# A change to a kernel

A Trainium2 kernel in Tile. Each change is traced through the code before it is run; then its result is given, and at the end why.

## The inputs

From the reference program:

~~~python
D_MODEL = 2048
BATCH = 1
SEQ = 256
DEPTH = 1
MEM_LEN = 256
CHUNK = 64
RET_HEADS = 4
RET_DK = 256
RET_DV = 256
GLA_HEADS = 4
GLA_DK = 128
GLA_DV = 256
GLA_LOWRANK = 16
GLA_TAU = 16.0
MIX_WIDTH = RET_HEADS * RET_DV + GLA_HEADS * GLA_DV
ROPE_BASE = 10000.0
MEM_HEADS = 4
MEM_HEAD_DIM = D_MODEL // MEM_HEADS
N_GROUPS = 4
EXPERTS_PER_GROUP = 8
N_EXPERTS = N_GROUPS * EXPERTS_PER_GROUP
EXPERT_FF = 512
FINE_TOP_K = 2
MOE_BLOCK = 128
LN_EPS = 1e-5
DEEPNORM_ALPHA = (2 * DEPTH) ** 0.25
DEEPNORM_BETA = (8 * DEPTH) ** -0.25
IN_SIZES = (RET_HEADS * RET_DK, RET_HEADS * RET_DK, RET_HEADS * RET_DV, RET_HEADS * RET_DV,
            GLA_HEADS * GLA_DK, GLA_HEADS * GLA_DK, GLA_HEADS * GLA_DV, GLA_HEADS * GLA_DV,
            GLA_LOWRANK)
IN_WIDTH = sum(IN_SIZES)
kernel_name = "hymba_retnet_gla_hmoe_deepnorm"
_drawn_inputs = setup_inputs
def setup_inputs(seed: int = 0) -> dict:
    key = jax.random.key(seed)
    ks = jax.random.split(key, 26)
    nrm = jax.random.normal
    L, D = DEPTH, D_MODEL
    offset = jax.random.randint(ks[2], (BATCH, 1), 0, 1024, dtype=jnp.int32)
    positions = offset + jnp.arange(SEQ, dtype=jnp.int32)[None, :]
    return {
        "x": nrm(ks[0], (BATCH, SEQ, D), jnp.float32),
        "mem": nrm(ks[1], (BATCH, MEM_LEN, D), jnp.float32),
        "positions": positions,
        "w_in": nrm(ks[3], (L, D, IN_WIDTH)) * D ** -0.5,
        "w_gla_a2": nrm(ks[4], (L, GLA_LOWRANK, GLA_HEADS * GLA_DK)) * GLA_LOWRANK ** -0.5,
        "b_gla_a": 0.1 * nrm(ks[5], (L, GLA_HEADS * GLA_DK)),
        "g_gla_norm": 1.0 + 0.02 * nrm(ks[6], (L, GLA_DV)),
        "w_mix_out": nrm(ks[7], (L, MIX_WIDTH, D)) * MIX_WIDTH ** -0.5 * DEEPNORM_BETA,
        "ln1_g": 1.0 + 0.02 * nrm(ks[8], (L, D)),
        "ln1_b": 0.02 * nrm(ks[9], (L, D)),
        "w_mq": nrm(ks[10], (L, D, D)) * D ** -0.5,
        "w_mk": nrm(ks[11], (L, D, D)) * D ** -0.5,
        "w_mv": nrm(ks[12], (L, D, D)) * D ** -0.5,
        "w_mo": nrm(ks[13], (L, D, D)) * D ** -0.5 * DEEPNORM_BETA,
        "ln2_g": 1.0 + 0.02 * nrm(ks[14], (L, D)),
        "ln2_b": 0.02 * nrm(ks[15], (L, D)),
        "w_route_group": nrm(ks[16], (L, D, N_GROUPS)) * D ** -0.5,
        "b_route_group": 0.01 * nrm(ks[17], (L, N_GROUPS)),
        "w_route_expert": nrm(ks[18], (L, D, N_EXPERTS)) * D ** -0.5,
        "b_route_expert": 0.01 * nrm(ks[19], (L, N_GROUPS, EXPERTS_PER_GROUP)),
        "w_exp_gate": nrm(ks[20], (L, N_EXPERTS, D, EXPERT_FF)) * D ** -0.5,
        "w_exp_up": nrm(ks[21], (L, N_EXPERTS, D, EXPERT_FF)) * D ** -0.5,
        "w_exp_down": nrm(ks[22], (L, N_EXPERTS, EXPERT_FF, D)) * EXPERT_FF ** -0.5 * DEEPNORM_BETA,
        "ln3_g": 1.0 + 0.02 * nrm(ks[23], (L, D)),
        "ln3_b": 0.02 * nrm(ks[24], (L, D)),
    }
def setup_inputs(seed=0):
    import zlib
    import numpy as np
    out = dict(_drawn_inputs(seed))
    spreads = {}
    factors = {'b_gla_a': 4.42,
     'g_gla_norm': 8.0,
     'b_route_group': 26.7,
     'b_route_expert': 13.577,
     'ln3_g': 8.314,
     'ln3_b': 8.186}
    for name, (base, spread) in spreads.items():
        noise = np.random.default_rng([zlib.crc32(name.encode()), seed]).standard_normal(out[name].shape)
        drawn = base * np.exp(spread * noise) if base else spread * noise
        out[name] = __import__('jax').numpy.asarray(drawn.astype(out[name].dtype))
    for name, factor in factors.items():
        out[name] = (out[name] * factor).astype(out[name].dtype)
    return out
~~~

## The kernel

This version passes the check below.

~~~python
import math
from contextlib import ExitStack
import numpy as np
import concourse.bass as bass
import concourse.tile as tile
from concourse import mybir
from concourse._compat import with_exitstack
F32 = mybir.dt.float32
F32R = mybir.dt.float32r
I32 = mybir.dt.int32
AF = mybir.ActivationFunctionType
OP = mybir.AluOpType
AX = mybir.AxisListType
PSUM = bass.MemoryType.PSUM
D = 2048
T = 256
EPS = 1e-5
ALPHA = 2.0 ** 0.25
NE = 32
FF = 512
CAP = 32
NU = 19
def bcast_rows(ap1d, n, off=0, parts=128):
    return bass.AP(tensor=ap1d.tensor, offset=ap1d.offset + off, ap=[[0, parts], [1, n]])
@with_exitstack
def layer(ctx: ExitStack, tc: tile.TileContext, a, out, dbg=None):
    nc = tc.nc
    pe, act, dve, pool, sp = nc.tensor, nc.scalar, nc.vector, nc.gpsimd, nc.sync
    cp = ctx.enter_context(tc.tile_pool(name="cp", bufs=1))
    up = ctx.enter_context(tc.tile_pool(name="up", bufs=NU))
    sm = ctx.enter_context(tc.tile_pool(name="sm", bufs=2))
    ps = ctx.enter_context(tc.tile_pool(name="ps", bufs=4, space=PSUM))
    ctx.enter_context(tc.manual_schedule())
    if dbg is None:
        dbg = lambda *_: None
    def unit(shape, dt=F32, name="u"):
        return up.tile(shape, dt, name=name, tag="u")
    def s1(name, shape=(128, T), dt=F32):
        return sm.tile(list(shape), dt, name=name, tag="s1", bufs=6)
    def s2(name, shape=(128, 2, T), dt=F32):
        return sm.tile(list(shape), dt, name=name, tag="s2", bufs=10)
    def acc_ps(shape=(128, 512)):
        return ps.tile(list(shape), F32, name="acc", tag="acc")
    def aux_ps(shape):
        return ps.tile(list(shape), F32, name="aux", tag="aux")
    mm = pe.matmul
    x2 = a["x"][0]
    mem2 = a["mem"][0]
    w_in = a["w_in"][0]
    w_mix, w_mq, w_mk, w_mv, w_mo = (a[n][0] for n in ("w_mix_out", "w_mq", "w_mk", "w_mv", "w_mo"))
    pieces, raws, splits = [], {}, {}
    state = dict(loaded=0, split=0, ahead=2)
    def dense_piece(w, c0, nk, ncol, k0):
        ap = w.rearrange("(k p) f -> p k f", p=128)[:, k0:k0 + nk, c0:c0 + ncol]
        def load():
            t = unit([128, nk, ncol], name="wr")
            sp.dma_start(out=t, in_=ap)
            return t
        pieces.append((load, nk, ncol))
        return len(pieces) - 1
    def ensure_load(n):
        while state["loaded"] < min(n, len(pieces)):
            i = state["loaded"]
            raws[i] = pieces[i][0]()
            state["loaded"] += 1
    def ensure_split(n):
        while state["split"] < min(n, state["ndense"]):
            i = state["split"]
            ensure_load(i + 1)
            _, nk, ncol = pieces[i]
            hi = unit([128, nk, ncol], F32R, name="wh")
            lo = unit([128, nk, ncol], F32R, name="wl")
            act.activation(hi, raws[i], AF.Copy)
            dve.tensor_tensor(lo, raws[i], hi.bitcast(F32), op=OP.subtract)
            splits[i] = (hi, lo)
            del raws[i]
            state["split"] += 1
    def get_split(i):
        ensure_split(i + 2)
        ensure_load(i + 2 + state["ahead"])
        return splits.pop(i)
    bgq = []
    flags = set()
    def need(f):
        while f not in flags:
            yield False
    def step():
        for g in list(bgq):
            try:
                if next(g) is not False:
                    return True
            except StopIteration:
                bgq.remove(g)
                return True
        return False
    def drain(gens=None):
        if gens is None:
            while bgq:
                assert step(), "background stuck"
        else:
            for g in gens:
                for r in g:
                    assert r is not False
    def l1_block(ids, xT, evac, nbg=2):
        accs = [acc_ps() for _ in range(2)]
        for q, i in enumerate(ids):
            hi, lo = get_split(i)
            for kc in range(4):
                xt = xT[q][:, kc]
                for t in range(2):
                    xh, xl = xt[:, 0, t * 128:(t + 1) * 128], xt[:, 1, t * 128:(t + 1) * 128]
                    mm(accs[t], xh, hi[:, kc], start=(q == 0 and kc == 0), stop=False)
                    mm(accs[t], xh, lo[:, kc], start=False, stop=False)
                    mm(accs[t], xl, hi[:, kc], start=False, stop=(q == 3 and kc == 3))
            for _ in range(nbg):
                step()
        evac(accs)
    def l2_block(ids, xT, evac, nbg=2):
        accs = [acc_ps() for _ in range(2)]
        for q, i in enumerate(ids):
            hi, lo = get_split(i)
            for kc in range(8):
                K = q * 8 + kc
                xt = xT[K // 4][:, K % 4]
                for f in range(2):
                    wh, wl = hi[:, kc, f * 128:(f + 1) * 128], lo[:, kc, f * 128:(f + 1) * 128]
                    if K < 15:
                        mm(accs[f].rearrange("p (a b) -> p a b", a=2), wh, xt, start=(K == 0), stop=False)
                        mm(accs[f][:, :T], wl, xt[:, 0], start=False, stop=False)
                    else:
                        mm(accs[f][:, :T], wl, xt[:, 0], start=False, stop=False)
                        mm(accs[f].rearrange("p (a b) -> p a b", a=2), wh, xt, start=False, stop=True)
            for _ in range(nbg):
                step()
        evac(accs)
    def l2_sum(dst, acc, scale=None):
        t = s1("l2t")
        if scale is None:
            act.activation(t, acc[:, T:], AF.Copy)
            dve.tensor_tensor(dst, acc[:, :T], t, op=OP.add)
        else:
            act.activation(t, acc[:, T:], AF.Copy, scale=scale)
            dve.scalar_tensor_tensor(dst, acc[:, :T], scale, t, op0=OP.mult, op1=OP.add)
    def l1_ids(w, c0):
        return [dense_piece(w, c0, 4, 512, 4 * q) for q in range(4)]
    def l2_ids(w, c0):
        return [dense_piece(w, c0, 8, 256, 8 * q) for q in range(2)]
    ident = cp.tile([128, 128], F32, name="ident")
    ij = cp.tile([128, T], F32, name="ij")
    pool.iota(ij, pattern=[[1, T]], base=0, channel_multiplier=-1, allow_small_or_imprecise_dtypes=True)
    dve.tensor_scalar(ident, ij[:, :128], 0.0, None, op0=OP.is_equal)
    xtok = [unit([128, D], name=f"xtok{t}") for t in range(2)]
    for t in range(2):
        for c in range(2):
            sp.dma_start(out=xtok[t][:, c * 1024:(c + 1) * 1024],
                         in_=x2[t * 128:(t + 1) * 128, c * 1024:(c + 1) * 1024])
    eps_t = cp.tile([128, 1], F32, name="eps_t")
    pool.memset(eps_t, EPS)
    ones = cp.tile([128, 128], F32, name="ones")
    pool.memset(ones, 1.0)
    RQ, RK, RV, RG, GQ, GK, GV, GG, GL = 0, 1024, 2048, 3072, 4096, 4608, 5120, 6144, 7168
    ids = {}
    for h in range(2):
        ids["gq", h] = l2_ids(w_in, GQ + 256 * h)
        ids["gk", h] = l2_ids(w_in, GK + 256 * h)
    for b in range(2):
        ids["gv", b] = l1_ids(w_in, GV + 512 * b)
    for b in range(2):
        ids["rv", b] = l1_ids(w_in, RV + 512 * b)
    for h in range(4):
        ids["rk", h] = l2_ids(w_in, RK + 256 * h)
        ids["rq", h] = l2_ids(w_in, RQ + 256 * h)
    for b in range(2):
        ids["rg", b] = l1_ids(w_in, RG + 512 * b)
    for b in range(2):
        ids["gg", b] = l1_ids(w_in, GG + 512 * b)
    NK1 = 3
    for b in range(NK1):
        ids["mk", b] = l2_ids(w_mk, 256 * b)
    for b in range(4):
        ids["mix", b] = l1_ids(w_mix, 512 * b)
    for b in range(NK1, 8):
        ids["mk", b] = l2_ids(w_mk, 256 * b)
    for b in range(4):
        ids["mv", b] = l1_ids(w_mv, 512 * b)
    for b in range(8):
        ids["mq", b] = l2_ids(w_mq, 256 * b)
    for b in range(4):
        ids["mo", b] = l1_ids(w_mo, 512 * b)
    state["ndense"] = len(pieces)
    def make_T(src, dst, affine=None, eng_alt=False):
        for q in range(8):
            p = aux_ps([128, 2, T])
            for k in range(2):
                kc = 2 * q + k
                for t in range(2):
                    pe.transpose(p[:, k, t * 128:(t + 1) * 128], src[t][:, kc * 128:(kc + 1) * 128], ident)
            d = dst[q // 2][:, (q % 2) * 2:(q % 2) * 2 + 2]
            if affine is None:
                act.activation(d[:, :, 0], p, AF.Copy)
                dve.tensor_tensor(d[:, :, 1], p, d[:, :, 0].bitcast(F32), op=OP.subtract)
            else:
                g, b = affine
                f = s2("fT")
                for k in range(2):
                    kc = 2 * q + k
                    dve.tensor_scalar(f[:, k], p[:, k], g[:, kc:kc + 1], b[:, kc:kc + 1], op0=OP.mult, op1=OP.add)
                act.activation(d[:, :, 0], f, AF.Copy)
                dve.tensor_tensor(d[:, :, 1], f, d[:, :, 0].bitcast(F32), op=OP.subtract)
            yield True
    def split_T(name):
        return [unit([128, 4, 2, T], F32R, name=f"{name}{i}") for i in range(4)]
    xT = split_T("xT")
    gen = make_T(xtok, xT)
    ensure_load(3)
    for _ in gen:
        pass
    ensure_split(2)
    pos_i = cp.tile([128, T], I32, name="pos_i")
    pool.dma_start(pos_i, bcast_rows(a["positions"][0], T))
    invf = cp.tile([128, 1], F32, name="invf")
    pool.dma_start(invf, a["inv_freq"])
    wgl = cp.tile([128, 16, 16], F32, name="wgl")
    pool.dma_start(wgl, w_in.rearrange("(k p) f -> p k f", p=128)[:, :, GL:GL + 16])
    wa2 = cp.tile([17, 512], F32, name="wa2")
    pool.dma_start(wa2[:16], a["w_gla_a2"][0])
    pool.dma_start(wa2[16:17], a["b_gla_a"])
    gnb = cp.tile([128, 256], F32, name="gnb")
    pool.dma_start(gnb, bcast_rows(a["g_gla_norm"][0], 256))
    lnr = cp.tile([32, 128], F32, name="lnr")
    pool.dma_start(lnr[0:16], a["ln1_g"].rearrange("l (k p) -> (l k) p", p=128))
    pool.dma_start(lnr[16:32], a["ln1_b"].rearrange("l (k p) -> (l k) p", p=128))
    ln2g = cp.tile([128, 16], F32, name="ln2g")
    pool.dma_start(ln2g, a["ln2_g"].rearrange("l (p k) -> (l p) k", k=16))
    ln2b = cp.tile([128, 16], F32, name="ln2b")
    pool.dma_start(ln2b, a["ln2_b"].rearrange("l (p k) -> (l p) k", k=16))
    wr = cp.tile([128, 16, 36], F32, name="wr")
    pool.dma_start(wr[:, :, 0:4], a["w_route_group"][0].rearrange("(p k) f -> p k f", k=16))
    pool.dma_start(wr[:, :, 4:36], a["w_route_expert"][0].rearrange("(p k) f -> p k f", k=16))
    br = cp.tile([128, 36], F32, name="br")
    pool.dma_start(br[:, 0:4], bcast_rows(a["b_route_group"][0], 4))
    pool.dma_start(br[:, 4:36], bcast_rows(a["b_route_expert"][0].rearrange("g e -> (g e)"), 32))
    glh = cp.tile([128, 16, 16], F32R, name="glh")
    gll = cp.tile([128, 16, 16], F32R, name="gll")
    act.activation(glh, wgl, AF.Copy)
    dve.tensor_tensor(gll, wgl, glh.bitcast(F32), op=OP.subtract)
    causal = cp.tile([128, T], F32, name="causal")
    ymask = cp.tile([128, 8, 128], mybir.dt.uint8, name="ymask")
    sincos = cp.tile([128, 2, T], F32, name="sincos")
    Dm = cp.tile([128, 4, 384], F32, name="Dm")
    def bg_consts():
        dve.tensor_scalar(causal, ij, 0.0, None, op0=OP.is_ge)
        ii = s1("ii", (128, 2, 128), I32)
        pool.iota(ii[:, 0], pattern=[[1, 128]], base=0, channel_multiplier=0)
        pool.iota(ii[:, 1], pattern=[[0, 128]], base=0, channel_multiplier=1)
        xo = s1("xo", (128, 128), I32)
        dve.tensor_tensor(xo, ii[:, 0], ii[:, 1], op=OP.bitwise_xor)
        xf = s1("xf", (128, 128))
        dve.tensor_copy(xf, xo)
        dve.tensor_tensor(xf, xf, causal[:, :128], op=OP.mult)
        dve.tensor_copy(ymask[:, 0], causal[:, :128])
        for l in range(7):
            dve.tensor_scalar(ymask[:, 1 + l], xf, float(2 ** l), None, op0=OP.is_ge)
        yield True
        ang = s1("ang")
        nn = s1("nn")
        dve.tensor_copy(ang, pos_i)
        dve.tensor_scalar(ang, ang, invf, None, op0=OP.mult)
        MAGIC = 12582912.0
        dve.tensor_scalar(nn, ang, float(np.float32(1.0 / (2 * math.pi))), MAGIC, op0=OP.mult, op1=OP.add)
        dve.tensor_scalar(nn, nn, MAGIC, None, op0=OP.subtract)
        c1 = 6.28125
        r = 2 * math.pi - c1
        c2 = float(np.float32(math.floor(r * 2 ** 21) / 2 ** 21))
        c3 = float(np.float32(r - c2))
        for c in (c1, c2, c3):
            dve.scalar_tensor_tensor(ang, nn, -c, ang, op0=OP.mult, op1=OP.add)
        yield True
        PI = 3.1415925
        cc = s1("cc")
        dve.tensor_scalar(cc, ang, math.pi / 2, None, op0=OP.add)
        dve.tensor_scalar(nn, cc, math.pi, -2 * math.pi, op0=OP.is_gt, op1=OP.mult)
        dve.tensor_tensor(cc, cc, nn, op=OP.add)
        dve.tensor_scalar(cc, cc, PI, -PI, op0=OP.min, op1=OP.max)
        dve.tensor_scalar(ang, ang, PI, -PI, op0=OP.min, op1=OP.max)
        act.activation(sincos[:, 0], cc, AF.Sin)
        act.activation(sincos[:, 1], ang, AF.Sin)
        yield True
        rel = s1("rel")
        dve.tensor_scalar(rel, ij, 0.0, None, op0=OP.max)
        for h in range(4):
            lg = float(np.log1p(-np.exp2(np.float32(-5.0 - h))).astype(np.float32))
            e = s1("dexp")
            act.activation(e, rel, AF.Exp, scale=lg)
            dve.scalar_tensor_tensor(Dm[:, h, :T], e, 0.0625, causal, op0=OP.mult, op1=OP.mult)
            dve.tensor_copy(Dm[:, h, T:], Dm[:, h, :128])
            if h % 2:
                yield True
        flags.add("consts")
        yield True
    gqk = unit([128, 2, 4, T], name="gqk")
    vt = [unit([128, D], name=f"vt{t}") for t in range(2)]
    mixed = [unit([128, D], name=f"mixed{t}") for t in range(2)]
    rstat = cp.tile([128, 2, 4, 2], F32, name="rstat")
    gss = cp.tile([128, 2, 4], F32, name="gss")
    rrs = cp.tile([128, 2, 8], F32, name="rrs")
    def bg_gla():
        yield from need("glr")
        yield from need("consts")
        pg = aux_ps([128, 2, 16])
        for t in range(2):
            for kc in range(16):
                xt = xT[kc // 4][:, kc % 4]
                xh, xl = xt[:, 0, t * 128:(t + 1) * 128], xt[:, 1, t * 128:(t + 1) * 128]
                mm(pg[:, t], xh, glh[:, kc], start=(kc == 0), stop=False)
                mm(pg[:, t], xh, gll[:, kc], start=False, stop=False)
                mm(pg[:, t], xl, glh[:, kc], start=False, stop=(kc == 15))
        glr = sm.tile([128, 2, 16], F32, name="glr", bufs=1)
        act.activation(glr, pg, AF.Copy)
        yield True
        pt = aux_ps([16, T])
        for t in range(2):
            pe.transpose(pt[:, t * 128:(t + 1) * 128], glr[:, t], ident)
        glrT = cp.tile([32, T], F32, name="glrT")
        pool.memset(glrT, 1.0)
        act.activation(glrT[:16], pt, AF.Copy)
        yield True
        lx = unit([128, 2, 2, 512], name="lx")
        la, ex = lx[:, 0], lx[:, 1]
        for t in range(2):
            pz = aux_ps([128, 512])
            mm(pz, glrT[:17, t * 128:(t + 1) * 128], wa2, start=True, stop=True)
            dve.tensor_scalar(la[:, t], pz, 0.0, None, op0=OP.min)
            act.activation(ex[:, t], pz, AF.Abs)
        yield True
        act.activation(ex, ex, AF.Exp, scale=-1.0)
        act.activation(ex, ex, AF.Ln, bias=1.0)
        dve.tensor_tensor(la, la, ex, op=OP.subtract)
        yield True
        gbE = unit([128, 2, 4, T], name="gbE")
        gb, E = gbE[:, 0], gbE[:, 1]
        for hp in range(2):
            pb = aux_ps([128, 2, T])
            for k in range(2):
                h = 2 * hp + k
                mm(pb[:, k], la[:, 0, h * 128:(h + 1) * 128], causal, start=True, stop=False)
                mm(pb[:, k, 128:], la[:, 1, h * 128:(h + 1) * 128], causal[:, :128], start=False, stop=True)
            act.activation(gb[:, 2 * hp:2 * hp + 2], pb, AF.Copy)
        yield True
        yield from need("gqk")
        dbg("gb", gb)
        gq, gk = gqk[:, 0], gqk[:, 1]
        Sa = unit([128, 3, 4, 128], name="Sa")
        S = [Sa[:, c] for c in range(3)]
        QK = [unit([128, 2, 4, T], name=f"QK{i}") for i in range(2)]
        QL = [t[:, 0] for t in QK]
        KL = [t[:, 1] for t in QK]
        levels = [1, 2, 4, 8, 16, 32, 64]
        def scores(qs, ks, mi):
            for c in range(2):
                p = aux_ps([128, 4, 128])
                for h in range(4):
                    mm(p[:, h], ks[:, h, c * 128:(c + 1) * 128], qs[:, h, c * 128:(c + 1) * 128],
                       start=True, stop=True)
                dve.copy_predicated(S[c], ymask[:, mi][:, None, :].to_broadcast([128, 4, 128]), p)
        def prep(li):
            l = levels[li]
            q, k = QL[li % 2], KL[li % 2]
            bv = gb.rearrange("p h (n two l) -> p (h n) two l", two=2, l=l)
            ev = E.rearrange("p h (n two l) -> p (h n) two l", two=2, l=l)
            n = 4 * T // (2 * l)
            ref = bv[:, :, 0, l - 1:l].to_broadcast([128, n, l])
            dve.tensor_tensor(ev[:, :, 0], ref, bv[:, :, 0], op=OP.subtract)
            dve.tensor_tensor(ev[:, :, 1], bv[:, :, 1], ref, op=OP.subtract)
            act.activation(E, E, AF.Exp, scale=1.0 / 16.0)
            if li < 2:
                dve.tensor_tensor(q, gq, E, op=OP.mult)
                dve.tensor_tensor(k, gk, E, op=OP.mult)
            else:
                v = lambda t: t.rearrange("p h (n two l) -> p (h n) two l", two=2, l=l)
                dve.tensor_tensor(v(q)[:, :, 1], v(gq)[:, :, 1], ev[:, :, 1], op=OP.mult)
                dve.tensor_tensor(v(k)[:, :, 0], v(gk)[:, :, 0], ev[:, :, 0], op=OP.mult)
        for c in range(3):
            pool.memset(S[c], 0.0)
        prep(0)
        yield True
        scores(gq, gk, 0)
        yield True
        for li in range(7):
            if li + 1 < 7:
                prep(li + 1)
            yield True
            scores(QL[li % 2], KL[li % 2], li + 1)
            yield True
        ref = gb[:, :, 127:128].to_broadcast([128, 4, 128])
        dve.tensor_tensor(E[:, :, :128], ref, gb[:, :, :128], op=OP.subtract)
        dve.tensor_tensor(E[:, :, 128:], gb[:, :, 128:], ref, op=OP.subtract)
        act.activation(E, E, AF.Exp, scale=1.0 / 16.0)
        dve.tensor_tensor(QL[0][:, :, 128:], gq[:, :, 128:], E[:, :, 128:], op=OP.mult)
        dve.tensor_tensor(KL[0][:, :, :128], gk[:, :, :128], E[:, :, :128], op=OP.mult)
        yield True
        p = aux_ps([128, 4, 128])
        for h in range(4):
            mm(p[:, h], KL[0][:, h, :128], QL[0][:, h, 128:], start=True, stop=True)
        act.activation(S[2], p, AF.Copy)
        yield True
        yield from need("gv")
        for hp in range(2):
            for t in range(2):
                po = aux_ps([128, 2, 256])
                for k in range(2):
                    h = 2 * hp + k
                    vs = slice(1024 + h * 256, 1024 + (h + 1) * 256)
                    if t == 0:
                        mm(po[:, k], S[0][:, h], vt[0][:, vs], start=True, stop=True)
                    else:
                        mm(po[:, k], S[2][:, h], vt[0][:, vs], start=True, stop=False)
                        mm(po[:, k], S[1][:, h], vt[1][:, vs], start=False, stop=True)
                for k in range(2):
                    h = 2 * hp + k
                    jk = s1("jk")
                    act.activation(jk, po[:, k], AF.Square, accum_out=gss[:, t, h:h + 1])
                dve.tensor_tensor(mixed[t][:, 1024 + hp * 512:1024 + (hp + 1) * 512].rearrange("p (a b) -> p a b", a=2),
                                  po, gnb[:, None, :].to_broadcast([128, 2, 256]), op=OP.mult)
                yield True
        g2 = sm.tile([128, 2, 4], F32, name="g2", bufs=1)
        act.activation(g2, gss, AF.Sqrt, bias=eps_t, scale=1.0 / 256.0)
        dve.reciprocal(rrs[:, :, 4:8], g2)
        flags.add("gla")
        yield True
    rot = {}
    def rotary(h, which):
        def evac(accs):
            t = s2("rt")
            for f in range(2):
                l2_sum(t[:, f], accs[f])
            u = s2("ru")
            w = s2("rw")
            dve.tensor_tensor(u, t, sincos[:, 0:1].to_broadcast([128, 2, T]), op=OP.mult)
            dve.tensor_tensor(w, t, sincos[:, 1:2].to_broadcast([128, 2, T]), op=OP.mult)
            r = s2("r" + which)
            dve.tensor_tensor(r[:, 0], u[:, 0], w[:, 1], op=OP.subtract)
            dve.tensor_tensor(r[:, 1], w[:, 0], u[:, 1], op=OP.add)
            rot[which, h] = r
            flags.add((which, h))
        return evac
    def bg_ret(h):
        yield from need(("q", h))
        q, k = rot["q", h], rot["k", h]
        p = aux_ps([128, 384])
        for d in range(2):
            mm(p[:, :T], k[:, d, :128], q[:, d], start=(d == 0), stop=(d == 1))
        for d in range(2):
            mm(p[:, T:], k[:, d, 128:], q[:, d, 128:], start=(d == 0), stop=(d == 1))
        s = s2("rS", (128, 384))
        dve.tensor_tensor(s, p, Dm[:, h], op=OP.mult)
        yield True
        vs = slice(h * 256, (h + 1) * 256)
        po = aux_ps([128, 2, 256])
        mm(po[:, 0], s[:, :128], vt[0][:, vs], start=True, stop=True)
        mm(po[:, 1], s[:, 128:256], vt[0][:, vs], start=True, stop=False)
        mm(po[:, 1], s[:, 256:], vt[1][:, vs], start=False, stop=True)
        for t in range(2):
            st = sm.tile([128, 6], F32, name="st", bufs=2)
            dve.bn_stats(st, po[:, t])
            dve.bn_aggr(rstat[:, t, h], st)
            act.activation(mixed[t][:, vs], po[:, t], AF.Copy)
        yield True
        if h == 3:
            r2 = sm.tile([128, 2, 4], F32, name="r2", bufs=1)
            act.activation(r2, rstat[:, :, :, 1], AF.Sqrt, bias=eps_t)
            dve.reciprocal(rrs[:, :, 0:4], r2)
            for t in range(2):
                for hh in range(4):
                    m = mixed[t][:, hh * 256:(hh + 1) * 256]
                    dve.tensor_scalar(m, m, rstat[:, t, hh, 0:1], rrs[:, t, hh:hh + 1],
                                      op0=OP.subtract, op1=OP.mult)
            flags.add("ret")
            yield True
    def ev_gqk(which, hp):
        def evac(accs):
            for f in range(2):
                h = 2 * hp + f
                l2_sum(gqk[:, which, h], accs[f], scale=128.0 ** -0.5 if which == 0 else None)
        return evac
    def ev_v(c0):
        def evac(accs):
            for t in range(2):
                act.activation(vt[t][:, c0:c0 + 512], accs[t], AF.Copy)
        return evac
    def ev_gate(c0, gla):
        def evac(accs):
            for t in range(2):
                g = s2("sg", (128, 512))
                act.activation(g, accs[t], AF.Silu)
                m = mixed[t][:, c0:c0 + 512]
                if not gla:
                    dve.tensor_tensor(m, m, g, op=OP.mult)
                else:
                    for k in range(2):
                        h = 4 + (c0 - 1024) // 256 + k
                        mk = m[:, k * 256:(k + 1) * 256]
                        dve.scalar_tensor_tensor(mk, mk, rrs[:, t, h:h + 1], g[:, k * 256:(k + 1) * 256],
                                                 op0=OP.mult, op1=OP.mult)
        return evac
    bgq.append(bg_consts())
    flags.add("glr")
    bgq.append(bg_gla())
    for h in range(4):
        bgq.append(bg_ret(h))
    for h in range(2):
        l2_block(ids["gq", h], xT, ev_gqk(0, h))
        l2_block(ids["gk", h], xT, ev_gqk(1, h))
    flags.add("gqk")
    for b in range(2):
        l1_block(ids["gv", b], xT, ev_v(1024 + 512 * b))
    flags.add("gv")
    for b in range(2):
        l1_block(ids["rv", b], xT, ev_v(512 * b))
    for h in range(4):
        l2_block(ids["rk", h], xT, rotary(h, "k"))
        l2_block(ids["rq", h], xT, rotary(h, "q"))
    drain()
    for b in range(2):
        l1_block(ids["rg", b], xT, ev_gate(512 * b, False))
    dbg("gla_raw", mixed[1])
    mtok = [unit([128, D], name=f"mtok{t}") for t in range(2)]
    for t in range(2):
        sp.dma_start(out=mtok[t], in_=mem2[t * 128:(t + 1) * 128])
    memT = split_T("memT")
    bgq.append(make_T(mtok, memT))
    for b in range(2):
        l1_block(ids["gg", b], xT, ev_gate(1024 + 512 * b, True))
    drain()
    dbg("mixed0", mixed[0])
    dbg("mixed1", mixed[1])
    mT = split_T("mT")
    bgq.append(make_T(mixed, mT))
    kT = [unit([128, 8, T], name=f"kT{i}") for i in range(2)]
    def ev_k(b):
        def evac(accs):
            for f in range(2):
                i = 2 * b + f
                l2_sum(kT[i // 8][:, i % 8], accs[f])
        return evac
    for b in range(NK1):
        l2_block(ids["mk", b], memT, ev_k(b))
    drain()
    h1 = [unit([128, D], name=f"h1_{t}") for t in range(2)]
    lnst = cp.tile([128, 2, 4, 6], F32, name="lnst")
    lnmv = cp.tile([128, 2, 2], F32, name="lnmv")
    lnrs = cp.tile([128, 2, 2], F32, name="lnrs")
    def load_res(b):
        xr = unit([128, 2, 1024], name="xr")
        sp.dma_start(out=xr, in_=x2.rearrange("(t p) d -> p t d", p=128)[:, :, 1024 * b:1024 * b + 1024])
        return xr
    def ev_mix(b, xr):
        def evac(accs):
            for t in range(2):
                d = h1[t][:, 512 * b:512 * b + 512]
                dve.scalar_tensor_tensor(d, xr[:, t, (b % 2) * 512:(b % 2) * 512 + 512], ALPHA, accs[t], op0=OP.mult, op1=OP.add)
                dve.bn_stats(lnst[:, t, b], d)
        return evac
    def ln_rstd():
        for t in range(2):
            dve.bn_aggr(lnmv[:, t], lnst[:, t].rearrange("p a b -> p (a b)"))
        act.activation(lnrs[:, :, 0], lnmv[:, :, 1], AF.Sqrt, bias=eps_t)
        dve.reciprocal(lnrs[:, :, 1], lnrs[:, :, 0])
    def normalize(h):
        ln_rstd()
        nb = sm.tile([128, 1], F32, name="nb", bufs=2)
        dve.scalar_tensor_tensor(nb, lnmv[:, 1, 0:1], -1.0, lnrs[:, 1, 1:2], op0=OP.mult, op1=OP.mult)
        act.activation(h[1], h[1], AF.Identity, scale=lnrs[:, 1, 1:2], bias=nb)
        dve.tensor_scalar(h[0], h[0], lnmv[:, 0, 0:1], lnrs[:, 0, 1:2], op0=OP.subtract, op1=OP.mult)
    for b in range(4):
        if b % 2 == 0:
            xr = load_res(b // 2)
        l1_block(ids["mix", b], mT, ev_mix(b, xr))
    pl = aux_ps([128, 32])
    pe.transpose(pl, lnr, ident[:32, :32])
    ln1T = cp.tile([128, 32], F32, name="ln1T")
    act.activation(ln1T, pl, AF.Copy)
    normalize(h1)
    h1T = split_T("h1T")
    bgq.append(make_T(h1, h1T, affine=(ln1T[:, 0:16], ln1T[:, 16:32])))
    vm = [unit([128, D], name=f"vm{t}") for t in range(2)]
    def ev_vm(b):
        def evac(accs):
            for t in range(2):
                act.activation(vm[t][:, 512 * b:512 * b + 512], accs[t], AF.Copy)
        return evac
    for b in range(NK1, 8):
        l2_block(ids["mk", b], memT, ev_k(b))
    drain()
    def bg_affine(h, g1, b1, scale=None):
        gt = unit([128, D], name="lng")
        bt = unit([128, D], name="lnb")
        sp.dma_start(out=gt, in_=bcast_rows(g1, D))
        sp.dma_start(out=bt, in_=bcast_rows(b1, D))
        yield True
        for t in range(2):
            for c in range(2):
                s = slice(c * 1024, (c + 1) * 1024)
                pool.tensor_tensor(h[t][:, s], h[t][:, s], gt[:, s], op=OP.mult)
                yield True
                pool.tensor_tensor(h[t][:, s], h[t][:, s], bt[:, s], op=OP.add)
                yield True
    for b in range(4):
        l1_block(ids["mv", b], memT, ev_vm(b))
    bgq.append(bg_affine(h1, a["ln1_g"][0], a["ln1_b"][0]))
    oT = split_T("oT")
    ISC = 512.0 ** -0.5
    qTs = {}
    def ev_q(b):
        h, half = divmod(b, 2)
        def evac(accs):
            if half == 0:
                qTs[h] = unit([128, 4, T], name="qT")
            for f in range(2):
                l2_sum(qTs[h][:, 2 * half + f], accs[f])
        return evac
    def bg_att(h):
        q = qTs[h]
        p = aux_ps([128, 2, T])
        for t in range(2):
            for f in range(4):
                i = 4 * h + f
                mm(p[:, t], q[:, f, t * 128:(t + 1) * 128], kT[i // 8][:, i % 8], start=(f == 0), stop=(f == 3))
        mx = sm.tile([128, 4, 2], F32, name="mx", bufs=2)
        dve.tensor_reduce(mx[:, 0], p, axis=AX.X, op=OP.max)
        dve.tensor_scalar(mx[:, 1], mx[:, 0], -ISC, None, op0=OP.mult)
        pr = s2("pr")
        for t in range(2):
            act.activation(pr[:, t], p[:, t], AF.Exp, bias=mx[:, 1, t:t + 1], scale=ISC,
                           accum_out=mx[:, 2, t:t + 1])
        dve.reciprocal(mx[:, 3], mx[:, 2])
        for t in range(2):
            dve.tensor_scalar(pr[:, t], pr[:, t], mx[:, 3, t:t + 1], None, op0=OP.mult)
        yield True
        pp = aux_ps([128, 2, T])
        for m in range(2):
            for t in range(2):
                pe.transpose(pp[:, m, t * 128:(t + 1) * 128], pr[:, t, m * 128:(m + 1) * 128], ident)
        pT = s2("pT")
        act.activation(pT, pp, AF.Copy)
        yield True
        for fp in range(2):
            po = aux_ps([128, 2, T])
            for k in range(2):
                i = 4 * h + 2 * fp + k
                for m in range(2):
                    mm(po[:, k], vm[m][:, i * 128:(i + 1) * 128], pT[:, m], start=(m == 0), stop=(m == 1))
            d = oT[h][:, 2 * fp:2 * fp + 2]
            act.activation(d[:, :, 0], po, AF.Copy)
            dve.tensor_tensor(d[:, :, 1], po, d[:, :, 0].bitcast(F32), op=OP.subtract)
            yield True
    for b in range(8):
        l2_block(ids["mq", b], h1T, ev_q(b))
        if b % 2:
            bgq.append(bg_att(b // 2))
    drain()
    h2 = [unit([128, D], name=f"h2_{t}") for t in range(2)]
    def ev_mo(b):
        def evac(accs):
            for t in range(2):
                d = h2[t][:, 512 * b:512 * b + 512]
                dve.scalar_tensor_tensor(d, h1[t][:, 512 * b:512 * b + 512], ALPHA, accs[t],
                                         op0=OP.mult, op1=OP.add)
                dve.bn_stats(lnst[:, t, b], d)
        return evac
    wg, wu, wd = a["w_exp_gate"][0], a["w_exp_up"][0], a["w_exp_down"][0]
    eids = {}
    def gu_piece(e, q):
        def load():
            t = unit([128, 2, 2, FF], name="gu")
            for s, w in ((0, wg), (1, wu)):
                sp.dma_start(out=t[:, :, s], in_=w[e].rearrange("(p k) f -> p k f", k=16)[:, 2 * q:2 * q + 2])
            return t
        pieces.append((load, 0, 0))
        return len(pieces) - 1
    def dn_piece(e, k):
        def load():
            t = unit([128, D], name="dn")
            sp.dma_start(out=t, in_=wd[e][k * 128:(k + 1) * 128])
            return t
        pieces.append((load, 0, 0))
        return len(pieces) - 1
    for e in range(NE):
        eids[e] = [gu_piece(e, q) for q in range(8)], [dn_piece(e, k) for k in range(4)]
    for b in range(4):
        l1_block(ids["mo", b], oT, ev_mo(b))
    ensure_load(state["ndense"] + 10)
    dbg("h1", h1[1])
    normalize(h2)
    dbg("n2", h2[0])
    hT = [unit([128, 8, T], name=f"hT{i}") for i in range(2)]
    for q in range(8):
        p = aux_ps([128, 2, T])
        for k in range(2):
            kc = 2 * q + k
            for t in range(2):
                pe.transpose(p[:, k, t * 128:(t + 1) * 128], h2[t][:, kc::16], ident)
        for k in range(2):
            kc = 2 * q + k
            d = hT[kc // 8][:, kc % 8]
            if k:
                act.activation(d, p[:, k], AF.Identity, scale=ln2g[:, kc:kc + 1], bias=ln2b[:, kc:kc + 1])
            else:
                dve.tensor_scalar(d, p[:, k], ln2g[:, kc:kc + 1], ln2b[:, kc:kc + 1], op0=OP.mult, op1=OP.add)
    pr_ = [aux_ps([128, 36]) for _ in range(2)]
    for kc in range(16):
        for t in range(2):
            mm(pr_[t], hT[kc // 8][:, kc % 8, t * 128:(t + 1) * 128], wr[:, kc], start=(kc == 0), stop=(kc == 15))
    rt = ctx.enter_context(tc.tile_pool(name="rt", bufs=1))
    def r(shape, name):
        return rt.tile([128] + shape, F32, name=name)
    desc = r([8], "desc")
    pool.iota(desc, pattern=[[-1, 8]], base=8, channel_multiplier=0, allow_small_or_imprecise_dtypes=True)
    io1 = r([CAP], "io1")
    pool.iota(io1, pattern=[[1, CAP]], base=1, channel_multiplier=0, allow_small_or_imprecise_dtypes=True)
    ustr = r([128], "ustr")
    dve.tensor_scalar(ustr, ij[:, :128], 0.0, None, op0=OP.is_gt)
    lg = r([2, 36], "lg")
    for t in range(2):
        dve.tensor_tensor(lg[:, t], pr_[t], br, op=OP.add)
    dbg("lg", lg)
    def bc(ap, shape):
        return ap.to_broadcast([128] + shape)
    def softmax(dst, src, n, nm):
        m, s = r([2, 1], nm + "m"), r([2, 1], nm + "s")
        dve.tensor_reduce(m, src, axis=AX.X, op=OP.max)
        dve.tensor_tensor(dst, src, bc(m, [2, n]), op=OP.subtract)
        act.activation(dst, dst, AF.Exp)
        dve.tensor_reduce(s, dst, axis=AX.X, op=OP.add)
        dve.reciprocal(s, s)
        dve.tensor_tensor(dst, dst, bc(s, [2, n]), op=OP.mult)
    def first_max(oh, p, n, nm):
        m, k = r([2, 1], nm + "x"), r([2, 1], nm + "k")
        dve.tensor_reduce(m, p, axis=AX.X, op=OP.max)
        dve.tensor_tensor(oh, p, bc(m, [2, n]), op=OP.is_equal)
        dve.tensor_tensor(oh, oh, bc(desc[:, None, :n], [2, n]), op=OP.mult)
        dve.tensor_reduce(k, oh, axis=AX.X, op=OP.max)
        dve.tensor_tensor(oh, oh, bc(k, [2, n]), op=OP.is_equal)
        return m
    pgr, oh4 = r([2, 4], "pgr"), r([2, 4], "oh4")
    softmax(pgr, lg[:, :, 0:4], 4, "g")
    psel = first_max(oh4, pgr, 4, "g")
    fsel4, fsel = r([2, 8, 4], "fsel4"), r([2, 8], "fsel")
    dve.tensor_tensor(fsel4, lg[:, :, 4:36].rearrange("p t (g e) -> p t e g", g=4),
                      bc(oh4[:, :, None, :], [2, 8, 4]), op=OP.mult)
    dve.tensor_reduce(fsel, fsel4, axis=AX.X, op=OP.add)
    p8, o1, o2 = r([2, 8], "p8"), r([2, 8], "o1"), r([2, 8], "o2")
    softmax(p8, fsel, 8, "f")
    m1 = first_max(o1, p8, 8, "f1")
    p8b = r([2, 8], "p8b")
    dve.scalar_tensor_tensor(p8b, o1, -2.0, p8, op0=OP.mult, op1=OP.add)
    m2 = first_max(o2, p8b, 8, "f2")
    A = r([2, NE], "A")
    a8 = r([2, 8], "a8")
    dve.tensor_tensor(a8, o1, o2, op=OP.add)
    A4 = A.rearrange("p t (g e) -> p t g e", g=4)
    for t in range(2):
        dve.tensor_tensor(A4[:, t], bc(oh4[:, t, :, None], [4, 8]), bc(a8[:, t, None, :], [4, 8]), op=OP.mult)
    prk = aux_ps([128, 2, NE])
    mm(prk[:, 0], ustr, A[:, 0], start=True, stop=True)
    mm(prk[:, 1], ones, A[:, 0], start=True, stop=False)
    mm(prk[:, 1], ustr, A[:, 1], start=False, stop=True)
    rk1 = r([2, NE], "rk1")
    dve.scalar_tensor_tensor(rk1, prk, 1.0, A, op0=OP.add, op1=OP.mult)
    dbg("rk1", rk1)
    P = unit([128, 2, NE, CAP], name="P")
    def onehot(e0, e1):
        for t in range(2):
            dve.tensor_tensor(P[:, t, e0:e1], bc(io1[:, None, :], [e1 - e0, CAP]),
                              bc(rk1[:, t, e0:e1, None], [e1 - e0, CAP]), op=OP.is_equal)
    GB = 4
    NB = NE // GB
    xe = {}
    def gather(b, evals=2):
        t_ = unit([128, 16, GB * CAP], name="xe")
        for q in range(4):
            p = aux_ps([128, 4, GB * CAP])
            for k in range(4):
                kc = 4 * q + k
                for t in range(2):
                    mm(p[:, k], h2[t][:, kc::16], P[:, t, b * GB:(b + 1) * GB],
                       start=(t == 0), stop=(t == 1))
            for k in range(4):
                kc = 4 * q + k
                if k % 2:
                    act.activation(t_[:, kc], p[:, k], AF.Identity, scale=ln2g[:, kc:kc + 1], bias=ln2b[:, kc:kc + 1])
                else:
                    dve.tensor_scalar(t_[:, kc], p[:, k], ln2g[:, kc:kc + 1], ln2b[:, kc:kc + 1],
                                      op0=OP.mult, op1=OP.add)
            yield True
        xe[b] = t_
    onehot(0, GB)
    for _ in gather(0):
        pass
    onehot(GB, NE)
    W = r([2, NE], "W")
    den, w8, w8b = r([2, 1], "den"), r([2, 8], "w8"), r([2, 8], "w8b")
    dve.tensor_tensor(den, m1, m2, op=OP.add)
    dve.reciprocal(den, den)
    dve.tensor_tensor(den, den, psel, op=OP.mult)
    dve.tensor_tensor(m1, m1, den, op=OP.mult)
    dve.tensor_tensor(m2, m2, den, op=OP.mult)
    dve.tensor_tensor(w8, o1, bc(m1, [2, 8]), op=OP.mult)
    dve.tensor_tensor(w8b, o2, bc(m2, [2, 8]), op=OP.mult)
    dve.tensor_tensor(w8, w8, w8b, op=OP.add)
    W4 = W.rearrange("p t (g e) -> p t g e", g=4)
    for t in range(2):
        dve.tensor_tensor(W4[:, t], bc(oh4[:, t, :, None], [4, 8]), bc(w8[:, t, None, :], [4, 8]), op=OP.mult)
    dbg("W", W)
    GT = unit([128, NB, T], name="GT")
    def bg_gt():
        Pg = unit([128, 2, NE, CAP], name="Pg")
        for t in range(2):
            dve.tensor_tensor(Pg[:, t], P[:, t], bc(W[:, t, :, None], [NE, CAP]), op=OP.mult)
        yield True
        for g in range(0, NB, 2):
            p = aux_ps([128, 2, T])
            for k in range(2):
                for t in range(2):
                    pe.transpose(p[:, k, t * 128:(t + 1) * 128],
                                 Pg[:, t, (g + k) * 4:(g + k + 1) * 4], ident)
            act.activation(GT[:, g:g + 2], p, AF.Copy)
            yield True
    fo = [unit([128, D], name=f"fo{t}") for t in range(2)]
    def bg_resid():
        gt = unit([128, D], name="lng")
        bt = unit([128, D], name="lnb")
        sp.dma_start(out=gt, in_=bcast_rows(a["ln2_g"][0], D))
        sp.dma_start(out=bt, in_=bcast_rows(a["ln2_b"][0], D))
        yield True
        for t in range(2):
            dve.scalar_tensor_tensor(fo[t], h2[t], ALPHA, gt, op0=OP.mult, op1=OP.mult)
            yield True
            dve.scalar_tensor_tensor(fo[t], bt, ALPHA, fo[t], op0=OP.mult, op1=OP.add)
            yield True
    bgq.append(bg_gt())
    bgq.append(bg_resid())
    state["ahead"] = 10
    ys = {}
    def get_raw(i):
        ensure_load(i + state["ahead"])
        return raws.pop(i)
    def combine(g):
        y = ys.pop(g)
        last = g == NB - 1
        for t in range(2):
            for c in range(4):
                p = aux_ps([128, 512])
                mm(p, GT[:, g, t * 128:(t + 1) * 128], y[:, c * 512:(c + 1) * 512], start=True, stop=True)
                d = fo[t][:, c * 512:(c + 1) * 512]
                dve.tensor_tensor(d, d, p, op=OP.add)
                if last:
                    dve.bn_stats(lnst[:, t, c], d)
                if c % 2 and not last:
                    yield True
    for e in range(NE):
        b, s = divmod(e, GB)
        if s == 1 and b + 1 < NB:
            bgq.append(gather(b + 1))
        gu_ids, dn_ids = eids[e]
        pg = acc_ps([128, 256])
        for q in range(8):
            w = get_raw(gu_ids[q])
            for k in range(2):
                kc = 2 * q + k
                for j in range(4):
                    mm(pg[32 * j:32 * j + 32].rearrange("p (a b) -> p a b", a=2),
                       xe[b][:, kc, s * CAP:(s + 1) * CAP], w[:, k, :, 128 * j:128 * j + 128],
                       start=(kc == 0), stop=(kc == 15))
            step()
        sg = sm.tile([128, 128], F32, name="esg", tag="e", bufs=6)
        act.activation(sg, pg[:, :128], AF.Silu)
        hh = sm.tile([128, 128], F32, name="ehh", tag="e", bufs=6)
        dve.tensor_tensor(hh, pg[:, 128:], sg, op=OP.mult)
        step()
        pt = aux_ps([128, 128])
        pe.transpose(pt, hh, ident)
        hht = sm.tile([128, 128], F32, name="eht", tag="e", bufs=6)
        act.activation(hht, pt, AF.Copy)
        py = acc_ps()
        for k in range(4):
            w = get_raw(dn_ids[k])
            for j in range(4):
                mm(py[32 * j:32 * j + 32], hht[:, 32 * k:32 * k + 32], w[:, 512 * j:512 * j + 512],
                   start=(k == 0), stop=(k == 3))
        if s == 0:
            ys[b] = unit([128, D], name="ys")
        for j in range(4):
            src, dst = py[32 * j:32 * j + 32], ys[b][32 * s:32 * s + 32, 512 * j:512 * j + 512]
            if j % 2:
                act.activation(dst, src, AF.Copy)
            else:
                dve.tensor_copy(dst, src)
        if s == GB - 1:
            bgq.append(combine(b))
        if e == NE - 1:
            g3 = unit([128, D], name="g3")
            b3 = unit([128, D], name="b3")
            sp.dma_start(out=g3, in_=bcast_rows(a["ln3_g"][0], D))
            sp.dma_start(out=b3, in_=bcast_rows(a["ln3_b"][0], D))
    drain()
    ln_rstd()
    for c in range(4):
        for t in range(2):
            d = fo[t][:, c * 512:(c + 1) * 512]
            sl = slice(c * 512, (c + 1) * 512)
            dve.scalar_tensor_tensor(d, d, lnmv[:, t, 0:1], g3[:, sl], op0=OP.subtract, op1=OP.mult)
            dve.scalar_tensor_tensor(d, d, lnrs[:, t, 1:2], b3[:, sl], op0=OP.mult, op1=OP.add)
            sp.dma_start(out=out[0, t * 128:(t + 1) * 128, sl], in_=d)
_INS = ["x", "mem", "positions", "w_in", "w_gla_a2", "b_gla_a", "g_gla_norm", "w_mix_out", "ln1_g", "ln1_b",
        "w_mq", "w_mk", "w_mv", "w_mo", "ln2_g", "ln2_b", "w_route_group", "b_route_group", "w_route_expert",
        "b_route_expert", "w_exp_gate", "w_exp_up", "w_exp_down", "ln3_g", "ln3_b"]
def _consts():
    half = 128
    f = np.float32(10000.0) ** (-np.arange(half, dtype=np.float32) / np.float32(half))
    return {"inv_freq": f.astype(np.float32).reshape(128, 1)}
def kernel(**inputs):
    import concourse.bacc as bacc
    from concourse.bass_utils import run_bass_kernel_spmd
    nc = bacc.Bacc("TRN2", target_bir_lowering=False, num_devices=1)
    arrays, aps = {}, {}
    feed = {n: np.ascontiguousarray(inputs[n]) for n in _INS}
    feed.update(_consts())
    for n, v in feed.items():
        arrays[f"in_{n}"] = v
        aps[n] = nc.dram_tensor(f"in_{n}", v.shape, mybir.dt.from_np(v.dtype), kind="ExternalInput").ap()
    out = nc.dram_tensor("out_0", (1, T, D), F32, kind="ExternalOutput").ap()
    with tile.TileContext(nc) as tc:
        layer(tc, aps, out)
    r = run_bass_kernel_spmd(nc, [arrays], core_ids=[0])
    return r.results[0]["out_0"]
~~~

## The check

Each version is built for the chip and then run in the instruction-level simulator with its race detector on. The run must end, and the outputs must be finite and agree with the reference within bounds. A version can fail by a data race, a semaphore race, a deadlock, NaN or inf, wrong values, a read of memory that it has not written, or a refusal by the build. The simulator fills memory that was never written with NaN and refuses most reads of bytes that still belong to an earlier tile. Tile gives a tile its slot at its first write; tiles of one tag take their slots in the order in which the code first writes them, while other ready work may be reordered; a deadlock over slots is found when the kernel is built.

## Change 1, to the kernel above

~~~diff
--- before.py
+++ after.py
@@ -4,6 +4,7 @@
 import concourse.bass as bass
 import concourse.tile as tile
 from concourse import mybir
+from concourse.bass import ds
 from concourse._compat import with_exitstack
 F32 = mybir.dt.float32
 F32R = mybir.dt.float32r
@@ -19,6 +20,8 @@
 NE = 32
 FF = 512
 CAP = 32
+FIRST = 16
+OV_AT = 31
 NU = 19
 def bcast_rows(ap1d, n, off=0, parts=128):
     return bass.AP(tensor=ap1d.tensor, offset=ap1d.offset + off, ap=[[0, parts], [1, n]])
@@ -38,7 +41,7 @@
     def s1(name, shape=(128, T), dt=F32):
         return sm.tile(list(shape), dt, name=name, tag="s1", bufs=6)
     def s2(name, shape=(128, 2, T), dt=F32):
-        return sm.tile(list(shape), dt, name=name, tag="s2", bufs=10)
+        return sm.tile(list(shape), dt, name=name, tag="s2", bufs=9)
     def acc_ps(shape=(128, 512)):
         return ps.tile(list(shape), F32, name="acc", tag="acc")
     def aux_ps(shape):
@@ -718,6 +721,8 @@
     pool.iota(desc, pattern=[[-1, 8]], base=8, channel_multiplier=0, allow_small_or_imprecise_dtypes=True)
     io1 = r([CAP], "io1")
     pool.iota(io1, pattern=[[1, CAP]], base=1, channel_multiplier=0, allow_small_or_imprecise_dtypes=True)
+    if FIRST < CAP:
+        pool.memset(io1[:, FIRST:], -1.0)
     ustr = r([128], "ustr")
     dve.tensor_scalar(ustr, ij[:, :128], 0.0, None, op0=OP.is_gt)
     lg = r([2, 36], "lg")
@@ -813,6 +818,90 @@
         dve.tensor_tensor(W4[:, t], bc(oh4[:, t, :, None], [4, 8]), bc(w8[:, t, None, :], [4, 8]), op=OP.mult)
     dbg("W", W)
     GT = unit([128, NB, T], name="GT")
+    pct = aux_ps([128, NE])
+    mm(pct, ones, A[:, 0], start=True, stop=False)
+    mm(pct, ones, A[:, 1], start=False, stop=True)
+    cmx, thr, nov = r([1], "cmx"), r([8], "thr"), r([1], "nov")
+    dve.tensor_reduce(cmx, pct, axis=AX.X, op=OP.max)
+    pool.iota(thr, pattern=[[CAP, 8]], base=FIRST, channel_multiplier=0, allow_small_or_imprecise_dtypes=True)
+    dve.tensor_scalar(thr, thr, cmx, None, op0=OP.is_lt)
+    dve.tensor_reduce(nov, thr, axis=AX.X, op=OP.add)
+    nit = rt.tile([128, 1], I32, name="nit")
+    dve.tensor_scalar(nit, nov, float(NE), None, op0=OP.mult)
+    cur = r([2], "cur")
+    pool.memset(cur[:, 0:1], 0.0)
+    pool.memset(cur[:, 1:2], float(FIRST))
+    ioe = r([NE], "ioe")
+    pool.iota(ioe, pattern=[[1, NE]], base=0, channel_multiplier=0, allow_small_or_imprecise_dtypes=True)
+    def overflow():
+        n = nc.values_load(nit[0:1, 0:1], min_val=0, max_val=8 * NE,
+                           skip_runtime_bounds_check_because="a sum of eight comparisons times NE")
+        with tc.For_i(0, n, 1) as i:
+            e = i % NE
+            sel, rs, ws, ge = r([NE], "osel"), r([2, 1], "ors"), r([2, 1], "ows"), r([1], "oge")
+            jk = r([2, NE], "ojk")
+            dve.tensor_scalar(sel, ioe, cur[:, 0:1], None, op0=OP.is_equal)
+            for dst, src in ((rs, rk1), (ws, W)):
+                dve.tensor_tensor(jk, src, bc(sel[:, None, :], [2, NE]), op=OP.mult)
+                dve.tensor_reduce(dst, jk, axis=AX.X, op=OP.add)
+            dve.tensor_scalar(rs, rs, cur[:, 1:2], None, op0=OP.subtract)
+            oP, oG = r([2, CAP], "oP"), r([2, CAP], "oG")
+            for t in range(2):
+                dve.tensor_scalar(oP[:, t], ov1, rs[:, t], None, op0=OP.is_equal)
+                dve.tensor_scalar(oG[:, t], oP[:, t], ws[:, t], None, op0=OP.mult)
+            dve.tensor_scalar(cur[:, 0:1], cur[:, 0:1], 1.0, None, op0=OP.add)
+            dve.tensor_scalar(ge, cur[:, 0:1], float(NE), None, op0=OP.is_ge)
+            for k, v in ((0, -float(NE)), (1, float(CAP))):
+                dve.scalar_tensor_tensor(cur[:, k:k + 1], ge, v, cur[:, k:k + 1], op0=OP.mult, op1=OP.add)
+            px = aux_ps([128, 16, CAP])
+            for kc in range(16):
+                for t in range(2):
+                    mm(px[:, kc], h2[t][:, kc::16], oP[:, t], start=(t == 0), stop=(t == 1))
+            ox = s2("ox", (128, 16, CAP))
+            for kc in range(16):
+                dve.tensor_scalar(ox[:, kc], px[:, kc], ln2g[:, kc:kc + 1], ln2b[:, kc:kc + 1],
+                                  op0=OP.mult, op1=OP.add)
+            pt = aux_ps([CAP, T])
+            for t in range(2):
+                pe.transpose(pt[:, t * 128:(t + 1) * 128], oG[:, t], ident)
+            oGT = s1("oGT", (CAP, T))
+            act.activation(oGT, pt, AF.Copy)
+            pg = acc_ps([128, 256])
+            for q in range(8):
+                w = unit([128, 2, 2, FF], name="gu")
+                for s, ww in ((0, wg), (1, wu)):
+                    sp.dma_start(out=w[:, :, s], in_=ww[ds(e, 1)].rearrange("o (p k) f -> p (o k) f", k=16)[:, 2 * q:2 * q + 2])
+                for k in range(2):
+                    kc = 2 * q + k
+                    for j in range(4):
+                        mm(pg[32 * j:32 * j + 32].rearrange("p (a b) -> p a b", a=2),
+                           ox[:, kc], w[:, k, :, 128 * j:128 * j + 128], start=(kc == 0), stop=(kc == 15))
+            sg = sm.tile([128, 128], F32, name="esg", tag="e", bufs=6)
+            act.activation(sg, pg[:, :128], AF.Silu)
+            hh = sm.tile([128, 128], F32, name="ehh", tag="e", bufs=6)
+            dve.tensor_tensor(hh, pg[:, 128:], sg, op=OP.mult)
+            ph = aux_ps([128, 128])
+            pe.transpose(ph, hh, ident)
+            hht = sm.tile([128, 128], F32, name="eht", tag="e", bufs=6)
+            act.activation(hht, ph, AF.Copy)
+            py = acc_ps()
+            for k in range(4):
+                w = unit([128, D], name="dn")
+                sp.dma_start(out=w, in_=wd[ds(e, 1)].rearrange("o (k p) f -> p (o k) f", p=128)[:, k])
+                for j in range(4):
+                    mm(py[32 * j:32 * j + 32], hht[:, 32 * k:32 * k + 32], w[:, 512 * j:512 * j + 512],
+                       start=(k == 0), stop=(k == 3))
+            oy = unit([CAP, D], name="oy")
+            for j in range(4):
+                act.activation(oy[:, 512 * j:512 * j + 512], py[32 * j:32 * j + 32], AF.Copy)
+            for t in range(2):
+                for c in range(4):
+                    p = aux_ps([128, 512])
+                    mm(p, oGT[:, t * 128:(t + 1) * 128], oy[:, c * 512:(c + 1) * 512], start=True, stop=True)
+                    d = fo[t][:, c * 512:(c + 1) * 512]
+                    dve.tensor_tensor(d, d, p, op=OP.add)
+    ov1 = r([CAP], "ov1")
+    pool.iota(ov1, pattern=[[1, CAP]], base=1, channel_multiplier=0, allow_small_or_imprecise_dtypes=True)
     def bg_gt():
         Pg = unit([128, 2, NE, CAP], name="Pg")
         for t in range(2):
@@ -898,6 +987,8 @@
                 dve.tensor_copy(dst, src)
         if s == GB - 1:
             bgq.append(combine(b))
+        if e == OV_AT:
+            overflow()
         if e == NE - 1:
             g3 = unit([128, D], name="g3")
             b3 = unit([128, D], name="b3")
~~~

### Trace

1. The hunks in order.
- Import of `ds`; constants `FIRST = 16`, `OV_AT = 31`.
- Tag `s2` goes from 10 to 9 slots of 2048 bytes.
- `io1[:, FIRST:]` is overwritten with -1.
- New counting code: `pct` (one aux bank), and `cmx`, `thr`, `nov`, `nit`, `cur`, `ioe` in pool `rt`.
- `overflow()`: a runtime loop with tiles in `rt`, `s1`, `s2`, `e`, `u`, `acc` and `aux`, DMAs indexed by `e`, and adds into `fo`. `ov1` is in `rt`.
- A call at `e == OV_AT`, ahead of the `g3`/`b3` loads.

2. Tag `s2` at 9 slots. Can the rotary results pile up? `bg_ret` sits behind `bg_gla` in `bgq`, so the steps are counted.
- `bg_consts` takes steps 1-7 (six yields, then the stop). `bg_gla` takes 8-12, then blocks on "gqk".
- The four gq/gk blocks give 4 x 4 = 16 steps.
- Steps 17 and 18 run `prep(0)` and the first `scores`; 19-32 the seven levels; 33 and 34 the cross block. "gv" is set after step 32. Steps 35-38 are the outputs, 39 the flag, 40 the stop.
- The rv blocks reach step 48, so GLA is gone before `rk` of head 0.
- "q",0 is set after `rq` of head 0; the four steps of the next `rk` block run `bg_ret(0)` to its stop in three.
- At the evac of `rq` of head 1 the live tiles are k1, rt, ru, rw, q1: five, plus perhaps `rS`. Nine slots suffice. Later users (`fT`, `sg`, `pr`, `pT`, `ox`) hold fewer.

3. Space, bytes per partition, rounded to 32.
- `cp`: 24192. `up`: 19 x 8192 = 155648.
- `sm` before: 6144 (s1) + 20480 (s2) + 3072 (e) + 384 for the small tags = 30080.
- `rt` before: 2912. Total 212832 against about 208 KiB.
- After: s2 gives back 2048. New in `rt`: `cmx`, `thr`, `nov`, `nit`, `cur` 160; `ioe` 128; `osel` 128; `ors`, `ows`, `oge` 96; `ojk`, `oP`, `oG` 768; `ov1` 128: 1408. Total 212192, which fits by about 600 bytes.

4. First pass with `io1` at 1..16 then -1. `rk1` is (rank+1)·A, hence 0 or at least 1, and never equals -1. Columns 16-31 of each expert in `P` are zero; `Pg` and `GT` are zero there too. `xe` holds `ln2b` in those columns, finite, and `GT` multiplies the result by 0. Iota and memset are both Pool writes to one tile, with Tile tracking the overlap.

5. Loop count. `pct` is ones·A[:,0] + ones·A[:,1], the count per expert on every partition, one start and one stop in its own bank. `thr` is 16, 48, ..., 240, compared `is_lt` with the maximum count. The mean load is 256·2/32 = 16, so some expert exceeds 16 unless all are equal. A maximum in 17..48 gives `nov` = 1, `nit` = 32; 256 gives 8 and 256, the `max_val`. The float 32.0 converts exactly to I32.

6. Trips. Trip 0: `cur` = (0, 16); `sel` picks expert 0; `rs` = rk1 - 16. A token of rank+1 = 17 gives 1 and matches `ov1` column 0; ranks up to 16 give at most 0 and unassigned tokens -16, so neither matches 1..32. Trip 17: `cur[0]` = 17, and i % 32 = 17 agrees. Trip 31: after the increment `cur[0]` = 32, `ge` = 1, giving cur = (0, 48), so a second round would take 49..80. `cur` is read by `rs` before it is updated, all on DVE under Tile's dependencies; the back edge is a drain plus barriers. Each row is covered once.

7. `px` is [128,16,32] fp32 = 2048 bytes, one bank. Does `start=(t == 0)` for kc = 1 harm kc = 0? The Trainium skill's PSUM page says `first_mm` clears bits, not data, and group kc = 0 has already closed. The data stays. `h2[t][:, kc::16]` with `ln2g[:, kc]` matches the mapping in `gather`.

8. `pg` and `py` write 32-partition column tiles at 0/32/64/96. The four groups open in one bank lie in different quadrants, and the PSUM page makes zero regions per quadrant, so they are independent. `hht[:, 32*k:...]` is [128,32]; `py[32j]` is [32,512], one bank. `oy` [32,2048] takes 8192 bytes, one `u` slot, and its four quarters are all written before the matmuls read them. `oGT` is 32 x 256 from `pt`, both halves written. K = 32 on both operands, starting at partition 0.

9. DMA shapes. `ww[ds(e, 1)]` is [1,2048,512], viewed as [128,16,512], slice [128,2,512], equal to `w[:, :, s]`. `wd[ds(e,1)]` views as [128,4,2048], `[:, k]` gives [128,2048]. Does merging `(o k)` work, since o's stride is 2048·512 and k's is 512 x 16 elements? With o of size 1 the merge is mathematically valid; whether the builder takes it is not in the printed lines. The same holds for `i % NE` as an index.

10. Slots of `u`. At e = 31 all pieces are loaded and popped. Live: `GT`, two `h2`, two `fo`, `ys[7]`: six. `h2` now lives longer, but after `gather(7)` finishes `P` is released; at e = 28 that makes `GT`, `h2` x2, `fo` x2, `xe[7]`, `ys[6]`, `ys[7]` = 8, plus up to 10 prefetched = 18 of 19. Inside the loop 13 tiles per trip are consumed in order by matmuls that need nothing later, so 13 free slots turn over. `g3`, `b3` come after. No cycle.

11. Order against the statistics. `combine(7)` is appended just before `overflow()` with no `step()` between, so its adds and `bn_stats(lnst...)` run in `drain()`, after the overflow adds. `combine(6)`, queued at e = 27, had over 30 steps. `fo` was written by `bg_resid` long before. LN3 therefore sees the complete sum.

12. Names and operands. `ov1` is assigned and iota'd before the call. `W`, `rk1`, `wg`, `wu`, `wd`, `fo` are bound by then. `s`, `w`, `e`, `pg`, `pt` are local to `overflow`, so the outer loop keeps its own. Pool touches only SBUF, and each DVE op has at most one PSUM tensor.

13. Weighing. No definite fault was met. The riskiest access is the runtime-indexed weight load `ww[ds(e, 1)].rearrange(...)`, whose value stays in 0..31 by `e = i % NE`; the riskiest ordering, overflow adds against the LN3 statistics, is closed by `bgq.append(combine(b))` being stepped only after `overflow()`. The remaining doubt is a build refusal of the size-1 merge or the modulo index. The forecast is that the version passes.

Verdict before the run: it passes the check (chance of passing: 79 in 100).

### Result

The version passed the check.

## Why change 1 passed

A near version deadlocked:

~~~text
DeadlockException: Deadlock detected!
Tile gu_6836 (needed by I-6747, BassTileLoopBlock from kernel.py::837) is waiting for a slot of tag 'u' of pool 'up' (bufs=19); only 18 of that tag's slots are held (by GT_6253, P_6181, dn_6730, fo0_6273, fo1_6274, gu_6645, gu_6656, gu_6667, gu_6678, gu_6689, gu_6709, gu_6716, gu_6723, h2_0_5486, h2_1_5487, xe_6184, xe_6477, ys_6428), but this control-flow block can't start until as many are free as its body uses.
If the tiles on a line above must be live at the same time, raise bufs= for their tag or give some of them another tag.
  line 1024, in kernel: with tile.TileContext(nc) as tc:
~~~

From that version to this one:

~~~diff
--- before.py
+++ after.py
@@ -21,6 +21,6 @@
 FF = 512
 CAP = 32
-FIRST = 32
-OV_AT = 2
+FIRST = 16
+OV_AT = 31
 NU = 19
 def bcast_rows(ap1d, n, off=0, parts=128):
@@ -722,4 +722,6 @@
     io1 = r([CAP], "io1")
     pool.iota(io1, pattern=[[1, CAP]], base=1, channel_multiplier=0, allow_small_or_imprecise_dtypes=True)
+    if FIRST < CAP:
+        pool.memset(io1[:, FIRST:], -1.0)
     ustr = r([128], "ustr")
     dve.tensor_scalar(ustr, ij[:, :128], 0.0, None, op0=OP.is_gt)
@@ -901,6 +903,4 @@
     ov1 = r([CAP], "ov1")
     pool.iota(ov1, pattern=[[1, CAP]], base=1, channel_multiplier=0, allow_small_or_imprecise_dtypes=True)
-    if FIRST < CAP:
-        pool.memset(io1[:, FIRST:], -1.0)
     def bg_gt():
         Pg = unit([128, 2, NE, CAP], name="Pg")
~~~

The easiest place to break is the start of `tc.For_i` in `overflow()`. Each trip takes 13 tiles of tag `u`: eight `gu`, four `dn` and one `oy`. The near version's message states the rule: the block "can't start until as many are free as its body uses".

With `OV_AT = 2`, 18 of 19 slots were held: `GT`, `P`, two `xe`, `ys`, two `h2`, two `fo`, eight `gu` and one `dn`. The nine weight tiles are the prefetch that `get_raw` makes with `state["ahead"] = 10`. Their readers, the matmuls of later experts, stand after the loop, so those slots could not come free before it. One slot was free.

With `OV_AT = 31`, every piece has been loaded and popped. `xe` of the last batch has had its last read, `P` was last read by `gather(7)`, and `combine(6)` has finished. Six tiles stay live: `GT`, two `h2`, two `fo` and `ys[7]`. That leaves 13 slots, exactly the tiles that one trip writes. Whether the builder counts all 13 as simultaneous is not printed; even then they fit, with none to spare.

The sum into `fo` is also complete before LN3, because `combine(7)` and its `bn_stats` run in `drain()`, after the call.

On a chip. No chip run of this version is shown, and a pass in the simulator leaves that open.

The trace in hindsight. The forecast was right. Step 10 decided it: six live tiles at the call and 13 tiles per trip, both recounted as correct. Its argument that "13 free slots turn over" is not what the builder requires; by the message, the 13 slots that this body takes must be free before the block starts. The count meets that rule, but the trace did not know it and did not see that the margin is zero if all 13 are counted. Its figure of 18 at e = 28 is one too high: `combine(6)` needs five steps and gets nine in that expert before `ys[7]` is first written, so `ys[6]` and `ys[7]` are not both needed. Step 13 then named the indexed weight load as the riskiest access, while the near version broke on slots.

Step 9 has one false number, which does not change its outcome: in `"o (p k) f -> p (o k) f"` with k=16 the stride of `k` is 512 elements, and 512 x 16 is the stride of `p`. The byte total of step 3 recounts to 212192, about 600 below the limit. The pass settles the doubts of steps 9 and 13: the builder accepts the size-1 merge and `i % NE` as an index.

To carry over. When a runtime loop is added between prefetched work in Tile, take a tag with more slots than the body has tiles of it, like `u` here: count its slots still held at the loop's start by tiles read in or after the loop, and compare what is free with all the new tiles of that tag that the body writes, not with what it holds at one moment.
